# A change to a kernel

A Trainium2 kernel in raw Bass. Each change is traced through the code before it is run; then its result is given, and at the end why.

## The inputs

From the reference program:

~~~python
D_MODEL = 2048
BATCH = 1
SEQ = 256
DEPTH = 1
DEC_BATCH = 8
DEC_SEQ = 1
PAST_LEN = 1024
PAGE_SIZE = 128
N_ATTN_HEADS = 16
HEAD_DIM = 64
ATTN_WIDTH = N_ATTN_HEADS * HEAD_DIM
MOBA_BLOCK = 256
MOBA_TOPK = 3
Q_SWEEP = 16
D_INNER = D_MODEL
SSM_HEADDIM = 64
N_SSM_HEADS = D_INNER // SSM_HEADDIM
N_SSM_GROUPS = 8
D_STATE = 128
CONV_WIDTH = 4
CONV_DIM = D_INNER + 2 * N_SSM_GROUPS * D_STATE
SSD_CHUNK = 128
D_FF = -(-8 * D_MODEL // (3 * 256)) * 256
EPS = 1e-6
IN_PROJ_DIM = 3 * ATTN_WIDTH + D_INNER + CONV_DIM + N_SSM_HEADS + 2 * D_MODEL
kernel_name = "moba_mamba2_gated_parallel_decoder_step"
_drawn_inputs = setup_inputs
def setup_inputs(seed: int = 0) -> dict:
    key = jax.random.key(seed)
    ks = jax.random.split(key, 28)
    f32 = jnp.float32
    n_pages = PAST_LEN // PAGE_SIZE
    n_used = DEC_BATCH * n_pages
    n_phys = n_used + (n_used + 3) // 4
    def nrm(k, shape, scale=1.0):
        return scale * jax.random.normal(k, shape, f32)
    def gain(k, n):
        return 1.0 + 0.05 * jax.random.normal(k, (DEPTH, n), f32)
    page_table = jax.random.permutation(ks[6], n_phys)[:n_used].reshape(DEC_BATCH, n_pages).astype(jnp.int32)
    dt0 = jnp.exp(jax.random.uniform(ks[11], (DEPTH, N_SSM_HEADS), f32, math.log(1e-3), math.log(1e-1)))
    dt_bias = dt0 + jnp.log(-jnp.expm1(-dt0))
    a_log = jnp.log(jax.random.uniform(ks[12], (DEPTH, N_SSM_HEADS), f32, 1.0, 16.0))
    return {
        "x_prompt": nrm(ks[0], (BATCH, SEQ, D_MODEL)),
        "x_sample": nrm(ks[1], (DEC_BATCH, DEC_SEQ, D_MODEL)),
        "cache_k": nrm(ks[2], (DEPTH, n_phys, PAGE_SIZE, N_ATTN_HEADS, HEAD_DIM)),
        "cache_v": nrm(ks[3], (DEPTH, n_phys, PAGE_SIZE, N_ATTN_HEADS, HEAD_DIM)),
        "state_conv": nrm(ks[4], (DEPTH, DEC_BATCH, CONV_WIDTH - 1, CONV_DIM)),
        "state_ssm": nrm(ks[5], (DEPTH, DEC_BATCH, N_SSM_HEADS, SSM_HEADDIM, D_STATE), 0.3),
        "page_table": page_table,
        "norm_mix_pre": gain(ks[7], D_MODEL),
        "w_in": nrm(ks[8], (DEPTH, D_MODEL, IN_PROJ_DIM), D_MODEL ** -0.5),
        "conv_w": nrm(ks[9], (DEPTH, CONV_WIDTH, CONV_DIM), CONV_WIDTH ** -0.5),
        "conv_b": nrm(ks[10], (DEPTH, CONV_DIM), 0.01),
        "dt_bias": dt_bias,
        "a_log": a_log,
        "d_skip": 1.0 + 0.05 * jax.random.normal(ks[13], (DEPTH, N_SSM_HEADS), f32),
        "ssm_norm": gain(ks[14], D_INNER),
        "w_attn_out": nrm(ks[15], (DEPTH, ATTN_WIDTH, D_MODEL), ATTN_WIDTH ** -0.5),
        "w_ssm_out": nrm(ks[16], (DEPTH, D_INNER, D_MODEL), D_INNER ** -0.5),
        "w_out": nrm(ks[17], (DEPTH, D_MODEL, D_MODEL), D_MODEL ** -0.5),
        "norm_mix_post": gain(ks[18], D_MODEL),
        "norm_ffn_pre": gain(ks[19], D_MODEL),
        "w_gate": nrm(ks[20], (DEPTH, D_MODEL, D_FF), D_MODEL ** -0.5),
        "w_up": nrm(ks[21], (DEPTH, D_MODEL, D_FF), D_MODEL ** -0.5),
        "w_down": nrm(ks[22], (DEPTH, D_FF, D_MODEL), D_FF ** -0.5),
        "norm_ffn_post": gain(ks[23], D_MODEL),
    }
def setup_inputs(seed=0):
    import zlib
    import numpy as np
    out = dict(_drawn_inputs(seed))
    spreads = {}
    factors = {'conv_b': 3.569}
    for name, (base, spread) in spreads.items():
        noise = np.random.default_rng([zlib.crc32(name.encode()), seed]).standard_normal(out[name].shape)
        drawn = base * np.exp(spread * noise) if base else spread * noise
        out[name] = __import__('jax').numpy.asarray(drawn.astype(out[name].dtype))
    for name, factor in factors.items():
        out[name] = (out[name] * factor).astype(out[name].dtype)
    return out
~~~

## The kernel

This version passes the check below. Parts that the changes do not touch are left out, as marked.

~~~python
import concourse.bass as bass
from concourse import mybir
from contextlib import ExitStack
fp32 = mybir.dt.float32
f32r = mybir.dt.float32r
i32 = mybir.dt.int32
ALU = mybir.AluOpType
ACT = mybir.ActivationFunctionType
AX = mybir.AxisListType
P = 128
D = 2048
KT = D // P
TP = 256
NB = 8
T = TP + NB
HEADS = 16
HD = 64
AW = HEADS * HD
AT = AW // P
SH = 32
NG = 8
NST = 128
XT = 16
CT = XT + 2 * NG
FF = 5632
FT = FF // P
# ... lines 27 to 33 left out
CONVC = CT * P
# ... lines 35 to 37 left out
LOADS = 5
K_PACE = 1.64
NEGF = -float(2 ** 99)
def bass_hybrid_decoder_layer(nc, a, o):
    ctx = ExitStack()
    with ctx:
        def sem(name):
            return ctx.enter_context(nc.semaphore(name))
# ... lines 46 to 57 left out
        ident = keep("ident", [P, P])
        ones = keep("ones", [P, P])
# ... lines 60 to 65 left out
        eps = keep("eps", [P, 1])
        gains = keep("gains", [P, 5, KT])
        conv_k = keep("conv_k", [P, 4, CT])
# ... lines 69 to 72 left out
        nsum = keep("nsum", [P, 4, 4])
        nsd = keep("nsd", [P, 4, 4])
        nrs = keep("nrs", [P, 4, 4])
# ... lines 76 to 80 left out
        def at(name, shape, dt, offset):
            n = 4
            for s in shape[1:]:
                n *= s
            assert arena + offset + n <= room_end, (name, arena + offset + n - room_end)
            return nc.alloc_sbuf_tensor_at(name, shape, dt, offset=arena + offset)
        K = 1024
        TB = T * 4
        x_hi = at("x_hi", [P, KT, T], f32r, 0)
        x_lo = at("x_lo", [P, KT, T], f32r, KT * TB)
# ... lines 91 to 99 left out
        bct = at("bct", [P, 2, 4, T], fp32, R0 + 4 * TB)
# ... lines 101 to 109 left out
        G0 = R1 + 14 * K
# ... lines 111 to 116 left out
        sc_end = sc_flat[:, (NPG + 1) * P:(NPG + 1) * P + HEADS]
# ... lines 118 to 124 stand in the diff
        J1 = J0 + CT * 44 + K
        dtok = at("dtok", [P, 2, 2, SH], fp32, J1)
        acum = at("acum", [P, 2, SH], fp32, J1 + 512)
        nacum = at("nacum", [P, 2, SH], fp32, J1 + 768)
        dend = at("dend", [P, 2, SH], fp32, J1 + 1024)
        cdec = at("cdec", [P, SH], fp32, J1 + 1280)
        scal = at("scal", [P, XT, 2 * NB], fp32, J1 + 1408)
        xdts = at("xdts", [P, XT, NB], fp32, J1 + 2432)
        ysam = at("ysam", [P, XT, NB], fp32, J1 + 2944)
# ... lines 134 to 144 stand in the diff
        cneg = at("cneg", [P, P], fp32, U0 + 41 * K + 512)
        ctok = at("ctok", [24, CONVC], fp32, V0)
# ... lines 147 to 172 left out
        E0 = A0 + 2 * FT * TB
        glu = at("glu", [P, 3, 2, T], fp32, E0)
        y1 = at("y1", [P, 2, D], fp32, 0)
        ftok = at("ftok", [P, 2, 3 * 512], fp32, 16 * K)
        ftok_s = at("ftok_s", [NB, 2 * 512], fp32, 28 * K)
# ... lines 178 to 183 stand in the diff
        q_row = nc.dram_tensor("q_row", [NB, AW], fp32, kind="Internal").ap()
        bc_row = nc.dram_tensor("bc_row", [4, 4 * NB, P], fp32, kind="Internal").ap()
# ... lines 186 to 233 left out
        for p, pr in enumerate(pairs):
# ... lines 235 to 243 left out
        def start_of(kind, i=0):
# ... lines 245 to 250 left out
        B_SO, B_AO, B_O, B_FF, B_DN = (start_of(k) for k in ("so", "ao", "o", "gate", "dn"))
# ... lines 252 to 255 left out
        SSD = [104, 116, 127, 138, 149, 160, 171, 182]
        SEL = 134
        CT_AT = 214
# ... lines 259 to 282 stand in the diff
         ff_lo, yo_done, y_out, dve_self, act_self, gp_self) = [sem(n) for n in names]
        free_out = [sem(f"free_out{n}") for n in range(2)]
        gs_out = [sem(f"gs_out{n}") for n in range(2)]
        ct_out = sem("ct_out")
        loaded = [sem(f"loaded{s}") for s in range(LOADS)]
# ... lines 288 to 294 stand in the diff
                eng.wait_ge(s, v)
        def then(eng, ins, s, v):
            ins.then_inc(s, 1)
            eng.wait_ge(s, v)
# ... lines 299 to 319 left out
        def conv_tile(kind, i, n):
            return {"x": 0, "b": XT, "c": XT + NG}[kind] + 2 * i + n
# ... lines 322 to 325 left out
        def conv_ready(eng, t):
            eng.wait_ge(xbc_done, conv_nth[t] + 1)
# ... lines 328 to 342 left out
        p_last_o = at_pair["o", 7]
# ... lines 344 to 349 stand in the diff
            sp.dma_start(xtok[0:NB, 2, :], a["x_sample"][:, 0, :]).then_inc(x_in[2], 16)
            for c in range(2):
                sp.dma_start(xtok[:, c, :], a["x_prompt"][0, c * P:(c + 1) * P, :]).then_inc(x_in[c], 16)
            def weights(n):
# ... lines 354 to 356 left out
                src = pr.w[kg * KG * P:(kg * KG + kts) * P, pr.col:pr.col + P * pr.halves]
# ... lines 358 to 364 stand in the diff
                if b == ROWS[0] + 5:
                    sp.wait_ge(row_cp, ROW_CP[0])
# ... lines 367 to 409 left out
            hs = a["state_ssm"][0].rearrange("b h p n -> b (h p) n")
            ho = o["ssm_sample"][0].rearrange("b h p n -> b (h p) n")
            def state_rows(x, n, r):
                return x[n, r * 512:(r + 1) * 512, :].rearrange("(t p) n -> p t n", p=P)
# ... lines 414 to 433 stand in the diff
                        sp.wait_ge(fin_cp, g + 1)
# ... lines 435 to 481 left out
            def side_work(b):
                row_stores(b)
# ... lines 484 to 489 stand in the diff
# ... lines 490 to 500 left out
            for n, (j, c) in enumerate(y_order):
                cols = slice(j * 512, (j + 1) * 512)
                sp.wait_ge(yo_done, n + 1)
                if c < 2:
# ... lines 505 to 512 stand in the diff
# ... lines 513 to 516 left out
        def _(gp):
# ... lines 518 to 521 left out
            def drained(ins):
                made[1] += 1
                then(gp, ins, gp_self, made[1])
# ... lines 525 to 529 left out
            for n, g in enumerate(("dt_bias", "a_log")):
                gp.dma_start(heads_c[:, n:n + 1], a[g][0].rearrange("(h o) -> h o", o=1)).then_inc(vecs_in, 16)
# ... lines 532 to 539 stand in the diff
            drained(gp.affine_select(out=cneg[:, :], in_=cneg[:, :], compare_op=ALU.is_ge, fill=NEGF, base=0,
# ... lines 541 to 548 left out
            drained(gp.memset(hmask[:, :], 0.0))
            drained(gp.memset(sc_end[:, :], 0.0))
# ... lines 551 to 556 stand in the diff
                drained(gp.tensor_copy(dskip[rows, :], dsk[rows, h:SH:2]))
            gp.wait_ge(cst_cp, 8)
# ... lines 559 to 566 left out
            def keys(b):
                for m in range(NB * NPG):
# ... lines 569 to 574 left out
                    gp.tensor_tensor(out=page_slot(m), in0=page_slot(m), in1=qb[:, n % 2, :], op=ALU.mult)\
                        .then_inc(k_mul, 1)
            def ends(b):
# ... lines 578 to 584 stand in the diff
                        then(gp, gp.tensor_tensor(out=by_head(xw1[:, 0]), in0=by_head(xdt[:, 0]), in1=w, op=ALU.mult),
                             xw_done, 3 * g + 1)
# ... lines 587 to 598 left out
        def _(act):
            def func(out, in_, f=ACT.Copy, **kw):
                return nc.scalar.activation(out, in_, f, **kw)
            self_count = [0]
            def drained(ins):
                self_count[0] += 1
                then(act, ins, act_self, self_count[0])
            def hi_half(b, blk):
                s = blk.load % LOADS
                if blk.n == 0:
# ... lines 609 to 614 stand in the diff
                    .then_inc(h_hi, 1)
# ... lines 616 to 647 stand in the diff
                    src = side[n % 4][:, 0:4 * 3 * NB].rearrange("p (t b w) -> p t b w", t=4, w=3)
                    func(state_t[:, 4 * n:4 * n + 4], src).then_inc(cst_cp, 1)
# ... lines 650 to 670 left out
            def time_steps(b):
# ... lines 672 to 679 left out
                if b == DT + 6:
                    act.wait_ge(dt_dve, 3)
# ... lines 682 to 695 stand in the diff
                    if d == 3:
                        act.wait_ge(k_out, 48)
# ... lines 698 to 726 left out
            def ssd(b):
                for g in range(NG):
                    d = b - SSD[g]
                    if d == 3:
                        if g % 2 == 0:
                            j = g // 2
                            conv_ready(act, conv_tile("c", j, 1))
                            wait(act, bc_tr, j)
# ... lines 735 to 746 stand in the diff
                                       bias=nacum[:, c, k:k + 1])
# ... lines 748 to 758 left out
                    if d == 12:
# ... lines 760 to 775 stand in the diff
                    func(sc[:, :, :, :], sc[:, :, :, :], ACT.Exp, scale=SCALE).then_inc(p_exp, 1)
# ... lines 777 to 892 left out
            def side_work(b):
# ... lines 894 to 896 left out
# ... lines 897 to 903 stand in the diff
# ... lines 904 to 909 left out
        def _(dve):
            v = nc.vector
            self_count = [0]
            def drained(ins):
                self_count[0] += 1
                then(dve, ins, dve_self, self_count[0])
# ... lines 916 to 919 left out
            def mul(out, x, y):
                return v.tensor_tensor(out, x, y, ALU.mult)
            def stt(out, x, scalar, y, op0, op1, **kw):
                return v.scalar_tensor_tensor(out=out, in0=x, scalar=scalar, in1=y, op0=op0, op1=op1, **kw)
            def lo_half(b, blk):
                s, cols = blk.load % LOADS, slice(blk.n * P, (blk.n + 1) * P)
# ... lines 926 to 931 stand in the diff
                    x_hi[:, k, :].bitcast(fp32), ALU.mult, ALU.subtract).then_inc(h_lo, 1)
            def token_rs(n):
                for c in range(3):
                    rows = P if c < 2 else NB
# ... lines 936 to 961 stand in the diff
                    then(dve, v.tensor_scalar(dt_w[:, 3, :], dt_w[:, 5, :], heads_c[:, 0:1], 0.0, ALU.add, ALU.max),
                         dt_dve, 1)
                    then(dve, v.tensor_tensor(dt_w[:, 4, :], dt_w[:, 3, :], dt_w[:, 2, :], ALU.add), dt_dve, 2)
# ... lines 965 to 978 stand in the diff
# ... lines 979 to 1030 left out
            def conv_finish(b):
                if b in CONV_FIN:
                    pr = pairs[CONV_FIN[b]]
                    for n in range(2):
                        t = conv_tile(pr.kind, pr.idx, n)
# ... lines 1036 to 1044 stand in the diff
            def ssd(b):
# ... lines 1046 to 1126 left out
            def values(b):
                for w in range(4):
# ... lines 1129 to 1132 left out
                    if b == VG[w] + 20:
                        dve.wait_ge(vs_mm, w + 1)
                        for h in range(2):
                            bs = slice(2 * w, 2 * w + 2)
                            ts = slice(4 * h, 4 * h + 4)
# ... lines 1138 to 1140 left out
                        ins.then_inc(v_cp, 1)
            def states(b):
# ... lines 1143 to 1158 stand in the diff
                        dve.wait_ge(st_sum, NB * (r + 1))
# ... lines 1160 to 1167 stand in the diff
                for g in range(NG):
# ... lines 1169 to 1281 left out
            def side_work(b):
# ... lines 1283 to 1288 left out
                keys(b)
# ... lines 1290 to 1295 stand in the diff
                rows_of(b, B_O, 8, 0)
# ... lines 1297 to 1310 left out
        def _(pe):
            mm = nc.tensor.matmul
            def turn(out, in_):
                k = in_.shape[0]
                if in_.shape[-1] == P:
                    return nc.tensor.transpose(out, in_, ident[0:k, 0:k])
                return mm(out, in_, ident[0:k, 0:k], start=True, stop=True)
            def products(b, blk):
# ... lines 1319 to 1324 stand in the diff
                s, cols = blk.load % LOADS, slice(blk.n * P, (blk.n + 1) * P)
                out = gemm_ps[2 * par + blk.n][:, 0:T]
# ... lines 1327 to 1329 left out
                for k in range(blk.kts):
                    x = blk.kg * KG + k
                    if fresh:
                        if pr.kind == "q":
                            pe.wait_ge(h_lo, x + 1)
                            if x + 6 < KT:
                                x_turn(x + 6)
                        if pr.kind == "gate":
                            pe.wait_ge(h_lo, KT + x + 1)
# ... lines 1339 to 1348 left out
                    ins = mm(out, w_lo[:, s, k, cols], pr.hi[:, x], start=False, stop=(x == pr.kt - 1))
                ins.then_inc(mm_done, 1)
# ... lines 1351 to 1361 stand in the diff
                pe.wait_ge(m_x1, 3 * (k // 4) + 3)
# ... lines 1363 to 1375 stand in the diff
                    pe.wait_ge(state_in, 16)
                    wait(pe, cst_cp, n - 3)
# ... lines 1378 to 1401 left out
            def time_steps(b):
                if b == DT + 7:
                    pe.wait_ge(dt_dve, 3)
                    pe.wait_ge(cst_cp, 8)
# ... lines 1406 to 1435 stand in the diff
                        for x, (q, keys) in enumerate(heads):
                            mm(side[x][:, 0:P], q[:, 0:P], keys[:, 0:P], start=True, stop=False, skip_group_check=True)
# ... lines 1438 to 1463 left out
            def ssd(b):
                for g in range(NG):
                    d = b - SSD[g]
                    j = g // 2
                    if d in (0, 4):
# ... lines 1469 to 1475 stand in the diff
                                k = 4 * g + h
                                ins = mm(side[1][:, h * P:(h + 1) * P], dtok[:, 1, 1, k:k + 1].to_broadcast([P, P]),
# ... lines 1478 to 1481 left out
                        else:
# ... lines 1483 to 1489 left out
                            if g % 2 == 0:
                                pe.wait_ge(bcs_cp, j + 1)
                                mm(side[2][0:4 * NB, 384:512], bcs[:, :], ident[:, :], start=True, stop=True)\
                                    .then_inc(bc_tr, 1)
# ... lines 1494 to 1499 stand in the diff
# ... lines 1500 to 1684 left out
~~~

## The check

Each version is built for the chip and then run in the instruction-level simulator with its race detector on. The run must end, and the outputs must be finite and agree with the reference within bounds. A version can fail by a data race, a semaphore race, a deadlock, NaN or inf, wrong values, a read of memory that it has not written, or a refusal by the build. The simulator fills memory that was never written with NaN and refuses most reads of bytes that still belong to an earlier tile.

## Change 1, to the kernel above

~~~diff
--- before.py
+++ after.py
@@ -118,7 +118,7 @@
         T0 = S0 + (NPG + 1) * P * 4 + 64
         st = at("st", [P, 3, 4, P], fp32, T0)
         stx = at("stx", [P, 4, P], fp32, T0 + 6 * K)
-        bc = at("bc", [P, 2, 4, P], fp32, T0 + 8 * K)
+        crows = at("crows", [P, 4, 2, P], fp32, T0 + 8 * K)
         J0 = T0 + 12 * K
         tails = at("tails", [P, 3 + NB, CT], fp32, J0)
         spre = at("spre", [P, CT, NB], fp32, J0 + CT * 44)
@@ -134,11 +134,15 @@
         zs = at("zs", [P, XT, NB], fp32, J1 + 3456)
         bcs = at("bcs", [P, 4 * NB], fp32, J1 + 3968)
         bcrow = at("bcrow", [4 * NB, P], fp32, J1 + 4096)
+        bcp = at("bcp", [P, 2, NB], fp32, J1 + 6656)
+        bcd = at("bcd", [P, 4, 2, NB], fp32, J1 + 6720)
         smp = at("smp", [P, 3, NB * AT], fp32, J1 + 4608)
         own_t = at("own_t", [P, NB * AT], fp32, J1 + 5376)
         own_p = at("own_p", [64, 2], fp32, J1 + 5632)
         xtok = at("xtok", [P, 3, D], fp32, U0)
         junk = at("junk", [P, 2, D], fp32, U0 + 24 * K)
+        junk2 = at("junk2", [P, 2, D // 2], fp32, G0)
+        junk3 = at("junk3", [P, D], fp32, G0 + 8 * K)
         cst_w = at("cst_w", [P, P], fp32, U0 + 40 * K)
         cst_v = at("cst_v", [7 * XT, P], fp32, U0 + 40 * K + 512)
         dsk = at("dsk", [P, SH], fp32, U0 + 41 * K)
@@ -178,6 +182,8 @@
         y1s = at("y1s", [NB, D], fp32, E0)
         ftok_e = at("ftok_e", [NB, 2, 512], fp32, E0 + 8 * K)
         r2b = at("r2b", [P, T], fp32, E0 + 6 * TB)
+        st2 = at("st2", [P, 2, 4, P], fp32, J1 + 2944)
+        brows = at("brows", [P, 2, 2, P], fp32, E0 + 9 * K)
         rdiag = at("rdiag", [P, 3, P], fp32, E0 + 7 * TB)
         gemm_ps = [ctx.enter_context(nc.psum_tensor(f"gemm{n}", [P, 512], fp32)) for n in range(4)]
         side = [ctx.enter_context(nc.psum_tensor(f"side{n}", [P, 512], fp32)) for n in range(4)]
@@ -259,24 +265,25 @@
         VG = [152 + 22 * w for w in range(4)]
         UN = [193, 195, 197, 199, 201, 203, 205, 207]
         STATE = [118 + 11 * m // 4 for m in range(4 * NB)]
+        FS = [B_FF + 12 + 5 * m for m in range(4 * NB)]
         K_AT = [26 + int(K_PACE * m) for m in range(NB * NPG)]
         V_AT = [VG[w] + 2 * g for w in range(4) for g in range(NPG)]
         names = (
             "hi_done lo_done mm_done rows_in vecs_in pages_in state_in cs_out consts_made cst_t rows_cp "
-            "x_sum2 x_sd x_rs x_half0 x_half1 x_tr h_hi h_lo cst_tr cst_cp row_tr row_cp k_out v_out q_put own_put "
-            "dt_act dt_dve dt_tr dt_tok dt_sum dt_ac dt_de ex_mm ex_cp spre_done conv_st conv_tanh xbc_done "
+            "x_sum2 x_sd x_rs x_half0 x_half1 xs_gp xs_pe xs_dve xs_act wrow_in x_tr h_hi h_lo cst_tr cst_cp row_tr row_cp k_out v_out q_put own_put "
+            "dt_act dt_dve dt_pe spre_done conv_st conv_tanh xbc_done "
             "ct_tr ct_cp s_mm s_max s_exp s_rcp s_norm pt_mm pt_cp pv_mm attn_cp gs_back r1_mm r0_mm "
             "tr_mm mk_mm cb_mm y_mm fin_mm cx_exp e_done bt_cp ht_cp fin_cp xdt_done m_done y_done xw_done fin_out "
-            "bcs_cp bc_tr bc_cp bc_out sx_mul stx_done st_sum z_tanh u_done qb_in k_mul k_red sel_mm max_dve max_tr "
+            "bcs_cp bc_tr bc_cp bc_out sx_mul bp_done bd_cp s2_dec s2_sum st_sum z_tanh u_done qb_in k_mul k_red sel_mm max_dve max_tr "
             "max_mm p_sub p_exp p_sum p_mm p_done v_mm vm_done vs_mm v_cp smp_cp own_mm own_done us_done un_sq un_mm un_sd un_mul u_hi u_lo "
             "a_hi_done a_lo_done ao_sum ao_hi ao_lo tk_sum tk_tr tk_cp0 tk_cp1 tk_sd m_x1 x1_back x1_out x1_in r2_sd "
             "r2_diag r2_mm ff_tanh ff_prod ff_hi ff_lo yo_done y_out dve_self act_self gp_self").split()
         (hi_done, lo_done, mm_done, rows_in, vecs_in, pages_in, state_in, cs_out, consts_made, cst_t, rows_cp,
-         x_sum2, x_sd, x_rs, x_half0, x_half1, x_tr, h_hi, h_lo, cst_tr, cst_cp, row_tr, row_cp, k_out, v_out, q_put,
-         own_put, dt_act, dt_dve, dt_tr, dt_tok, dt_sum, dt_ac, dt_de, ex_mm, ex_cp, spre_done, conv_st,
+         x_sum2, x_sd, x_rs, x_half0, x_half1, xs_gp, xs_pe, xs_dve, xs_act, wrow_in, x_tr, h_hi, h_lo, cst_tr, cst_cp, row_tr, row_cp, k_out, v_out, q_put,
+         own_put, dt_act, dt_dve, dt_pe, spre_done, conv_st,
          conv_tanh, xbc_done, ct_tr, ct_cp, s_mm, s_max, s_exp, s_rcp, s_norm, pt_mm, pt_cp, pv_mm, attn_cp,
          gs_back, r1_mm, r0_mm, tr_mm, mk_mm, cb_mm, y_mm, fin_mm, cx_exp, e_done, bt_cp, ht_cp, fin_cp,
-         xdt_done, m_done, y_done, xw_done, fin_out, bcs_cp, bc_tr, bc_cp, bc_out, sx_mul, stx_done, st_sum, z_tanh,
+         xdt_done, m_done, y_done, xw_done, fin_out, bcs_cp, bc_tr, bc_cp, bc_out, sx_mul, bp_done, bd_cp, s2_dec, s2_sum, st_sum, z_tanh,
          u_done, qb_in, k_mul, k_red, sel_mm, max_dve, max_tr, max_mm, p_sub, p_exp, p_sum, p_mm, p_done, v_mm, vm_done,
          vs_mm, v_cp, smp_cp, own_mm, own_done, us_done, un_sq, un_mm, un_sd, un_mul, u_hi, u_lo, a_hi_done, a_lo_done, ao_sum, ao_hi, ao_lo, tk_sum,
          tk_tr, tk_cp0, tk_cp1, tk_sd, m_x1, x1_back, x1_out, x1_in, r2_sd, r2_diag, r2_mm, ff_tanh, ff_prod, ff_hi,
@@ -288,7 +295,8 @@
         x_in = [sem(f"x_in{c}") for c in range(3)]
         kv_in = [sem(f"kv_in{s}") for s in range(4)]
         st_in = [sem(f"st_in{s}") for s in range(3)]
-        st_out = [sem(f"st_out{s}") for s in range(3)]
+        s2_in = [sem(f"s2_in{s}") for s in range(2)]
+        s2_out = [sem(f"s2_out{s}") for s in range(2)]
         MASKS = 16
         def wait(eng, s, v):
             if v > 0:
@@ -344,6 +352,8 @@
         other = 2 * (p_last_o % 2)
         h_bank = [[side[0], side[1], side[2], side[3], gemm_ps[2], gemm_ps[3]],
                   [gemm_ps[other], gemm_ps[other + 1], side[3]]]
+        sq_s = junk3[0:NB, :]
+        xs_t = junk[:, 1, 0:KT * NB].rearrange("p (k b) -> p k b", b=NB)
         block = ctx.enter_context(nc.Block())
         @block.sync
         def _(sp):
@@ -358,7 +368,8 @@
                 if n >= LOADS:
                     sp.wait_ge(mm_done, last_of_load[n - LOADS] + 1)
                 if n == 1:
-                    sp.wait_ge(rows_in, 16 * 7)
+                    sp.wait_ge(rows_in, 16 * 6)
+                    sp.wait_ge(wrow_in, 16)
                 sp.dma_start(raw[:, s, 0:kts, 0:P * pr.halves], src.rearrange("(k p) n -> p k n", p=P))\
                     .then_inc(loaded[s], 16)
             def row_stores(b):
@@ -414,20 +425,30 @@
             def states(b):
                 for m in range(4 * NB):
                     r, n = m // NB, m % NB
-                    if b == STATE[m] + 3:
-                        sp.wait_ge(st_sum, m + 1)
-                        sp.dma_start(state_rows(ho, n, r), st[:, m % 3]).then_inc(st_out[m % 3], 16)
-                    if b == STATE[m] - 3:
+                    if b == max(STATE[m] - 6, SSD[2 * r] + 10):
                         if m == 0:
                             for put in gs_out:
                                 sp.wait_ge(put, 16 * 4)
                         if n == 0:
                             sp.wait_ge(bc_out, 16 * (r + 1))
-                        wait(sp, st_out[m % 3], 16 * (m // 3))
+                        wait(sp, st_sum, m - 2)
                         sp.dma_start(st[:, m % 3], state_rows(hs, n, r)).then_inc(st_in[m % 3], 16)
-                        rows = bc_row[r].rearrange("(w b) n -> b w n", b=NB)[n]
-                        wait(sp, st_sum, m - 1)
-                        sp.dma_start(bc[:, m % 2], rows.partition_broadcast(P)).then_inc(st_in[m % 3], 16)
+                        rows = bc_row[r].rearrange("(w b) n -> b w n", b=NB)[n, 2:4]
+                        sp.dma_start(crows[:, m % 3], rows.partition_broadcast(P)).then_inc(st_in[m % 3], 16)
+            def new_states(b):
+                for m in range(4 * NB):
+                    r, n = m // NB, m % NB
+                    if b == FS[m] + 4:
+                        sp.wait_ge(s2_sum, m + 1)
+                        sp.dma_start(state_rows(ho, n, r), st2[:, m % 2]).then_inc(s2_out[m % 2], 16)
+                    if b == FS[m] - 4:
+                        if m == 0:
+                            sp.wait_ge(us_done, 4)
+                            sp.wait_ge(v_cp, 4)
+                        wait(sp, s2_out[m % 2], 16 * (m // 2))
+                        sp.dma_start(st2[:, m % 2], state_rows(hs, n, r)).then_inc(s2_in[m % 2], 16)
+                        rows = bc_row[r].rearrange("(w b) n -> b w n", b=NB)[n, 0:2]
+                        sp.dma_start(brows[:, m % 2], rows.partition_broadcast(P)).then_inc(s2_in[m % 2], 16)
             def ssd_stores(b):
                 for g in range(NG):
                     if b == SSD[g] + 14:
@@ -484,6 +505,7 @@
                 gate_rows(b)
                 ssd_stores(b)
                 states(b)
+                new_states(b)
                 key_loads(b)
                 value_loads(b)
                 tail_stores(b)
@@ -505,8 +527,8 @@
                     sp.dma_start(o["y_prompt"][0, c * P:(c + 1) * P, cols], y1[:, c, cols]).then_inc(y_out, 16)
                 else:
                     sp.dma_start(o["y_sample"][:, 0, cols], y1s[:, cols]).then_inc(y_out, 16)
-            for s in range(3):
-                sp.wait_ge(st_out[s], 16 * len(range(s, 4 * NB, 3)))
+            for s in range(2):
+                sp.wait_ge(s2_out[s], 16 * 2 * NB)
             sp.wait_ge(k_out, 48)
             sp.wait_ge(v_out, 48)
             sp.wait_ge(fin_out, 16 * NG)
@@ -532,8 +554,8 @@
             gp.dma_start(dsk[:, :], a["d_skip"][0].partition_broadcast(P)).then_inc(vecs_in, 16)
             gp.dma_start(pages[0:1, :], a["page_table"].rearrange("b g -> (b g)").rearrange("(o n) -> o n", o=1))\
                 .then_inc(pages_in, 16)
-            gp.dma_start(ctok[:, :], a["state_conv"][0].rearrange("b w c -> (b w) c")).then_inc(state_in, 16)
-            gp.dma_start(o["conv_sample"][0, :, 0:2, :], a["state_conv"][0, :, 1:3, :]).then_inc(cs_out, 16)
+            gp.wait_ge(x_rs, 1)
+            gp.tensor_scalar(xtok[0:NB, 2, :], xtok[0:NB, 2, :], nrs[0:NB, 0, 2:3], None, ALU.mult).then_inc(xs_gp, 1)
             drained(gp.affine_select(out=upper[:, :], in_=ones[:, :], compare_op=ALU.is_ge, fill=0.0, base=0,
                                      pattern=[[1, P]], channel_multiplier=-1))
             drained(gp.memset(cneg[:, :], 0.0))
@@ -551,6 +573,9 @@
             for off in (0, 32, 72, 104):
                 drained(gp.affine_select(out=hmask[:, :], in_=hmask[:, :], compare_op=ALU.not_equal, fill=1.0,
                                          base=-off, pattern=[[-1, 8]], channel_multiplier=1))
+            gp.wait_ge(loaded[0], 16)
+            gp.dma_start(ctok[:, :], a["state_conv"][0].rearrange("b w c -> (b w) c")).then_inc(state_in, 16)
+            gp.dma_start(o["conv_sample"][0, :, 0:2, :], a["state_conv"][0, :, 1:3, :]).then_inc(cs_out, 16)
             gp.wait_ge(vecs_in, 48)
             for h in range(2):
                 rows = slice(h * HD, (h + 1) * HD)
@@ -578,7 +603,7 @@
                 for g in range(NG):
                     d = b - SSD[g]
                     if d == 4:
-                        gp.wait_ge(dt_de, 2)
+                        gp.wait_ge(dt_act, 8)
                         gp.wait_ge(xdt_done, 2 * g + 1)
                         wait(gp, fin_mm, g)
                         w = dend[:, 0, 4 * g:4 * g + 4].unsqueeze(2).to_broadcast([P, 4, HD])
@@ -609,6 +634,9 @@
                     act.wait_ge(loaded[s], 16 * (blk.load // LOADS + 1))
                 wait(act, mm_done, b - RING + 1)
                 func(w_hi[:, b % RING, 0:blk.kts], raw[:, s, 0:blk.kts, blk.n * P:(blk.n + 1) * P]).then_inc(hi_done, 1)
+            def x_first_hi(k):
+                act.wait_ge(x_tr, k + 1)
+                func(x_hi[:, k, 0:TP], h_bank[0][k % 6][:, 0:TP], scale=gains[:, 0, k:k + 1]).then_inc(h_hi, 1)
             def h_hi_of(k, gain, m):
                 act.wait_ge(x_tr, KT * m + k + 1)
                 func(x_hi[:, k, :], h_bank[m][k % len(h_bank[m])][:, 0:T], scale=gains[:, gain, k:k + 1])\
@@ -616,32 +644,36 @@
             for n, g in enumerate(("norm_mix_pre", "norm_mix_post", "norm_ffn_pre", "norm_ffn_post", "ssm_norm")):
                 act.dma_start(cst_v[n * XT:(n + 1) * XT, :], a[g][0].rearrange("(k p) -> k p", p=P)).then_inc(rows_in, 16)
             act.dma_start(cst_v[5 * XT:7 * XT, :], a["conv_b"][0].rearrange("(k p) -> k p", p=P)).then_inc(rows_in, 16)
-            act.dma_start(cst_w[:, :], a["conv_w"][0].rearrange("n (k p) -> (n k) p", p=P)).then_inc(rows_in, 16)
+            act.dma_start(cst_w[:, :], a["conv_w"][0].rearrange("n (k p) -> (n k) p", p=P)).then_inc(wrow_in, 16)
             act.wait_ge(consts_made, 3)
             func(nsd[:, 3, 3:4], eps[:, 0:1], ACT.Sqrt)
             act.wait_ge(x_sum2, 1)
             func(nsd[0:NB, 0, 2:3], nsum[0:NB, 0, 2:3], ACT.Sqrt, bias=eps[0:NB, 0:1], scale=1.0 / D).then_inc(x_sd, 1)
-            act.wait_ge(x_rs, 1)
-            func(xtok[0:NB, 2, :], xtok[0:NB, 2, :], scale=nrs[0:NB, 0, 2:3]).then_inc(x_half0, 1)
             act.wait_ge(x_in[0], 16)
-            drained(func(junk[:, 0, :], xtok[:, 0, :], ACT.Square, accum_out=nsum[:, 0, 0:1]))
-            func(nsd[:, 0, 0:1], nsum[:, 0, 0:1], ACT.Sqrt, bias=eps[:, 0:1], scale=1.0 / D).then_inc(x_sd, 1)
+            drained(func(junk[:, 0, 0:1024], xtok[:, 0, 0:1024], ACT.Square, accum_out=nsum[:, 0, 0:1]))
+            act.wait_ge(x_sum2, 2)
+            func(nsd[:, 0, 0:1], nsum[:, 0, 0:1], ACT.Sqrt, bias=nsum[:, 3, 0:1], scale=1.0 / D).then_inc(x_sd, 1)
             act.wait_ge(x_rs, 2)
-            for n in range(2):
-                half = xtok[:, 0, n * 1024:(n + 1) * 1024]
-                func(half, half, scale=nrs[:, 0, 0:1]).then_inc(x_half0, 1)
-            act.wait_ge(x_sum2, 2)
-            func(nsd[:, 0, 1:2], nsum[:, 0, 1:2], ACT.Sqrt, bias=eps[:, 0:1], scale=1.0 / D).then_inc(x_sd, 1)
+            func(xtok[:, 0, 0:1024], xtok[:, 0, 0:1024], scale=nrs[:, 0, 0:1]).then_inc(x_half0, 1)
+            act.wait_ge(x_in[1], 16)
+            drained(func(junk[:, 0, 1024:2048], xtok[:, 1, 0:1024], ACT.Square, accum_out=nsum[:, 0, 1:2]))
+            act.wait_ge(x_sum2, 3)
+            func(nsd[:, 0, 1:2], nsum[:, 0, 1:2], ACT.Sqrt, bias=nsum[:, 3, 1:2], scale=1.0 / D).then_inc(x_sd, 1)
             act.wait_ge(cst_t, 1)
             func(gains[:, :, :], gemm_ps[0][:, 0:5 * XT].rearrange("p (n k) -> p n k", k=XT)).then_inc(rows_cp, 1)
             func(conv_bias[:, :], gemm_ps[0][:, 5 * XT:7 * XT], scale=0.5).then_inc(rows_cp, 1)
-            act.wait_ge(cst_t, 2)
-            func(conv_k[:, :, :], gemm_ps[1][:, 0:P].rearrange("p (n k) -> p n k", k=CT), scale=0.5).then_inc(rows_cp, 1)
-            act.wait_ge(rows_cp, 3)
+            func(xtok[:, 0, 1024:2048], xtok[:, 0, 1024:2048], scale=nrs[:, 0, 0:1]).then_inc(x_half0, 1)
+            act.wait_ge(xs_dve, 1)
+            func(x_hi[:, :, TP:T], xs_t).then_inc(xs_act, 1)
             def x_first(b):
                 if b < 3:
                     for k in range((0, 8, 14)[b], (8, 14, 16)[b]):
-                        h_hi_of(k, 0, 0)
+                        x_first_hi(k)
+                if b == 0:
+                    act.wait_ge(cst_t, 2)
+                    func(conv_k[:, :, :], gemm_ps[1][:, 0:P].rearrange("p (n k) -> p n k", k=CT), scale=0.5)\
+                        .then_inc(rows_cp, 1)
+                    act.wait_ge(rows_cp, 3)
                 n = b - 11
                 if 0 <= n < 8:
                     act.wait_ge(cst_tr, n + 1)
@@ -682,14 +714,14 @@
                     func(dt_w[:, 3, 0:NB], dt_w[:, 4, TP:T]).then_inc(dt_act, 1)
                     func(dt_w[:, 3, NB:2 * NB], dt_w[:, 5, TP:T], ACT.Exp).then_inc(dt_act, 1)
                 if b == DT + 17:
-                    act.wait_ge(dt_ac, 2)
-                    func(dend[:, :, :], dend[:, :, :], ACT.Exp).then_inc(dt_de, 1)
-                    func(cdec[:, :], side[3][:, P + 3 * SH:P + 4 * SH], ACT.Exp).then_inc(dt_de, 1)
-                    func(nacum[:, :, :], acum[:, :, :], scale=-1.0).then_inc(dt_de, 1)
+                    act.wait_ge(dt_dve, 6)
+                    func(dend[:, :, :], dend[:, :, :], ACT.Exp).then_inc(dt_act, 1)
+                    func(cdec[:, :], side[3][:, P + 3 * SH:P + 4 * SH], ACT.Exp).then_inc(dt_act, 1)
+                    func(nacum[:, :, :], acum[:, :, :], scale=-1.0).then_inc(dt_act, 1)
                 if b == DT + 22:
-                    act.wait_ge(ex_mm, 1)
+                    act.wait_ge(dt_pe, 3)
                     func(scal[:, :, :], side[3][:, 0:XT * 2 * NB].rearrange("p (t n) -> p t n", n=2 * NB))\
-                        .then_inc(ex_cp, 1)
+                        .then_inc(dt_act, 1)
             def attention(b):
                 for i in range(AT):
                     d = b - ATT - 5 * i
@@ -735,12 +767,14 @@
                             func(bcs[:, :].rearrange("p (t b) -> p t b", b=NB), bct[:, j % 2, :, TP:T]).then_inc(bcs_cp, 1)
                         act.wait_ge(tr_mm, 2 * g + 1)
                         wait(act, fin_mm, g)
+                        if g % 2 == 0:
+                            func(bcd[:, g // 2], side[2][:, 384:400].rearrange("p (t b) -> p t b", b=NB)).then_inc(bd_cp, 1)
                         func(btok[:, 0, :], side[2][:, 256:384]).then_inc(bt_cp, 1)
                         func(cexp[:, :], side[1][:, :], ACT.Exp).then_inc(cx_exp, 1)
                     if d in (4, 7):
                         c = d // 7
                         act.wait_ge((r0_mm, mk_mm)[c], g + 1)
-                        act.wait_ge(dt_de, 3)
+                        act.wait_ge(dt_act, 9)
                         for h in range(4):
                             k = 4 * g + h
                             ins = func(dec[:, c, h * P:(h + 1) * P], side[c][:, h * P:(h + 1) * P], ACT.Exp,
@@ -760,16 +794,14 @@
                         act.wait_ge(fin_mm, g + 1)
                         wait(act, fin_out, 16 * g)
                         func(hfin[:, :, :], side[1][:, 0:256].rearrange("p (t n) -> p t n", t=2)).then_inc(fin_cp, 1)
-            def states(b):
+            def new_states(b):
                 for m in range(4 * NB):
-                    if b == STATE[m]:
-                        r, n = m // NB, m % NB
-                        act.wait_ge(sx_mul, r + 1)
-                        act.wait_ge(st_in[m % 3], 32 * (m // 3 + 1))
-                        wait(act, st_sum, m)
+                    if b == FS[m]:
+                        r, n, s = m // NB, m % NB, m % 2
+                        act.wait_ge(s2_in[s], 32 * (m // 2 + 1))
                         for t in range(4):
-                            ins = func(stx[:, t, :], bc[:, m % 2, t // 2, :], scale=xdts[:, 4 * r + t, n:n + 1])
-                        ins.then_inc(stx_done, 1)
+                            ins = func(st2[:, s, t, :], st2[:, s, t, :], scale=scal[:, 4 * r + t, NB + n:NB + n + 1])
+                        ins.then_inc(s2_dec, 1)
             def softmax(b):
                 if b == SEL + 11:
                     act.wait_ge(p_sub, 1)
@@ -897,7 +929,7 @@
                 attention(b)
                 conv_tanh_of(b)
                 ssd(b)
-                states(b)
+                new_states(b)
                 softmax(b)
                 u_norm(b)
                 conv_tails(b)
@@ -926,6 +958,10 @@
                 dve.wait_ge(hi_done, b + 1)
                 v.tensor_tensor(w_lo[:, s, 0:blk.kts, cols], raw[:, s, 0:blk.kts, cols],
                                 w_hi[:, b % RING, 0:blk.kts].bitcast(fp32), ALU.subtract).then_inc(lo_done, 1)
+            def x_first_lo(k):
+                dve.wait_ge(h_hi, k + 1)
+                stt(x_lo[:, k, 0:TP], h_bank[0][k % 6][:, 0:TP], gains[:, 0, k:k + 1],
+                    x_hi[:, k, 0:TP].bitcast(fp32), ALU.mult, ALU.subtract).then_inc(h_lo, 1)
             def h_lo_of(k, gain, m):
                 dve.wait_ge(h_hi, KT * m + k + 1)
                 stt(x_lo[:, k, :], h_bank[m][k % len(h_bank[m])][:, 0:T], gains[:, gain, k:k + 1],
@@ -936,26 +972,32 @@
                     ins = v.reciprocal(nrs[0:rows, n, c:c + 1], nsd[0:rows, n, c:c + 1])
                 drained(ins)
             dve.wait_ge(x_in[2], 16)
-            stt(junk[0:NB, 1, :], xtok[0:NB, 2, :], 1.0, xtok[0:NB, 2, :], ALU.mult, ALU.mult,
+            stt(sq_s, xtok[0:NB, 2, :], 1.0, xtok[0:NB, 2, :], ALU.mult, ALU.mult,
                 accum_out=nsum[0:NB, 0, 2:3]).then_inc(x_sum2, 1)
             dve.wait_ge(x_sd, 1)
             v.reciprocal(nrs[0:NB, 0, 2:3], nsd[0:NB, 0, 2:3]).then_inc(x_rs, 1)
-            dve.wait_ge(x_sd, 2)
-            v.reciprocal(nrs[:, 0, 0:1], nsd[:, 0, 0:1]).then_inc(x_rs, 1)
-            dve.wait_ge(x_in[1], 16)
-            dve.wait_ge(x_sum2, 1)
-            stt(junk[:, 1, :], xtok[:, 1, :], 1.0, xtok[:, 1, :], ALU.mult, ALU.mult,
-                accum_out=nsum[:, 0, 1:2]).then_inc(x_sum2, 1)
-            dve.wait_ge(x_sd, 3)
-            then(dve, v.reciprocal(nrs[:, 0, 1:2], nsd[:, 0, 1:2]), x_rs, 3)
+            dve.wait_ge(consts_made, 3)
+            for c in range(2):
+                dve.wait_ge(x_in[c], 16)
+                half = xtok[:, c, 1024:2048]
+                drained(stt(junk2[:, c, :], half, 1.0, half, ALU.mult, ALU.mult, accum_out=nsum[:, 1, c:c + 1]))
+                v.tensor_scalar(nsum[:, 3, c:c + 1], nsum[:, 1, c:c + 1], 1.0 / D, eps[:, 0:1], ALU.mult, ALU.add)\
+                    .then_inc(x_sum2, 1)
+                dve.wait_ge(x_sd, 2 + c)
+                then(dve, v.reciprocal(nrs[:, 0, c:c + 1], nsd[:, 0, c:c + 1]), x_rs, 2 + c)
             for n in range(2):
                 half = xtok[:, 1, n * 1024:(n + 1) * 1024]
                 v.tensor_scalar(half, half, nrs[:, 0, 1:2], None, ALU.mult).then_inc(x_half1, 1)
-            dve.wait_ge(rows_cp, 3)
+            dve.wait_ge(rows_cp, 2)
+            dve.wait_ge(xs_pe, 1)
+            then(dve, v.tensor_tensor(xs_t, gemm_ps[1][:, P:2 * P].rearrange("p (k b) -> p k b", b=NB),
+                                      gains[:, 0, :].unsqueeze(2).to_broadcast([P, KT, NB]), ALU.mult), xs_dve, 1)
+            dve.wait_ge(xs_act, 1)
+            v.tensor_tensor(x_lo[:, :, TP:T], xs_t, x_hi[:, :, TP:T].bitcast(fp32), ALU.subtract).then_inc(xs_dve, 1)
             def x_first(b):
                 if b < 3:
                     for k in range((0, 8, 14)[b], (8, 14, 16)[b]):
-                        h_lo_of(k, 0, 0)
+                        x_first_lo(k)
             def time_steps(b):
                 if b == DT + 4:
                     dve.wait_ge(dt_act, 4)
@@ -965,14 +1007,14 @@
                     then(dve, v.tensor_scalar(dt_w[:, 5, :], dt_w[:, 4, :], heads_c[:, 2:3], -1.0, ALU.mult, ALU.mult),
                          dt_dve, 3)
                 if b == DT + 9:
-                    dve.wait_ge(dt_tr, 1)
-                    v.tensor_copy(dtok[:, :, :, :].rearrange("p k c h -> p (k c h)"), side[3][:, 0:P]).then_inc(dt_tok, 1)
+                    dve.wait_ge(dt_pe, 1)
+                    v.tensor_copy(dtok[:, :, :, :].rearrange("p k c h -> p (k c h)"), side[3][:, 0:P]).then_inc(dt_dve, 1)
                 if b == DT + 13:
-                    dve.wait_ge(dt_sum, 1)
+                    dve.wait_ge(dt_pe, 2)
                     then(dve, v.tensor_copy(acum[:, :, :].rearrange("p c h -> p (c h)"), side[3][:, P:P + 2 * SH]),
-                         dt_ac, 1)
+                         dt_dve, 5)
                     v.tensor_tensor(dend[:, :, :].rearrange("p c h -> p (c h)"), side[3][:, P + 2 * SH:P + 4 * SH],
-                                    acum[:, :, :].rearrange("p c h -> p (c h)"), ALU.subtract).then_inc(dt_ac, 1)
+                                    acum[:, :, :].rearrange("p c h -> p (c h)"), ALU.subtract).then_inc(dt_dve, 1)
             def own_scores(b):
                 if b == ROWS[2] + 6:
                     dve.wait_ge(row_cp, ROW_CP[2])
@@ -1036,9 +1078,14 @@
                         dve.wait_ge(conv_tanh, conv_nth[t] + 1)
                         stt(conv_dst(t), conv_th[:, n, :], 1.0, conv_out[:, n, :], ALU.add, ALU.mult)\
                             .then_inc(xbc_done, 1)
+                    if pr.kind == "c":
+                        j = pr.idx
+                        conv_ready(dve, conv_tile("c", j, 1))
+                        wait(dve, bd_cp, j)
+                        mul(bcp[:, :, :], bct[:, j % 2, 0:2, TP:T], bct[:, j % 2, 2:4, TP:T]).then_inc(bp_done, 1)
                     if pr.kind == "x" and pr.idx % 2:
                         r = pr.idx // 2
-                        dve.wait_ge(ex_cp, 1)
+                        dve.wait_ge(dt_act, 10)
                         conv_ready(dve, 4 * r + 3)
                         mul(xdts[:, 4 * r:4 * r + 4, :], u[:, 4 * r:4 * r + 4, TP:T], scal[:, 4 * r:4 * r + 4, 0:NB])\
                             .then_inc(sx_mul, 1)
@@ -1143,16 +1190,22 @@
                 for m in range(4 * NB):
                     if b == STATE[m] + 1:
                         r, n, s = m // NB, m % NB, m % 3
-                        dve.wait_ge(stx_done, m + 1)
-                        for t in range(4):
-                            ins = stt(st[:, s, t, :], st[:, s, t, :], scal[:, 4 * r + t, NB + n:NB + n + 1], stx[:, t, :],
-                                      ALU.mult, ALU.add)
-                        drained(ins)
-                        cb = bc[:, m % 2, 2:4, :].unsqueeze(2).to_broadcast([P, 2, 2, P])
+                        dve.wait_ge(st_in[s], 32 * (m // 3 + 1))
+                        wait(dve, st_sum, m)
+                        c = crows[:, s].unsqueeze(2).to_broadcast([P, 2, 2, P])
                         drained(mul(stx[:, :, :].rearrange("p (g t) n -> p g t n", g=2),
-                                    st[:, s].rearrange("p (g t) n -> p g t n", g=2), cb))
+                                    st[:, s].rearrange("p (g t) n -> p g t n", g=2), c))
                         v.tensor_reduce(out=ysam[:, 4 * r:4 * r + 4, n], in_=stx[:, :, :], axis=AX.X, op=ALU.add)\
                             .then_inc(st_sum, 1)
+            def new_states(b):
+                for m in range(4 * NB):
+                    if b == FS[m] + 1:
+                        r, n, s = m // NB, m % NB, m % 2
+                        dve.wait_ge(s2_dec, m + 1)
+                        for t in range(4):
+                            ins = stt(st2[:, s, t, :], brows[:, s, t // 2, :], xdts[:, 4 * r + t, n:n + 1], st2[:, s, t, :],
+                                      ALU.mult, ALU.add)
+                        ins.then_inc(s2_sum, 1)
             def sample_u(b):
                 for r in range(4):
                     if b == max(STATE[NB * r + 7] + 2, evac_at(at_pair["z", 2 * r + 1]) + 1):
@@ -1160,8 +1213,16 @@
                         dve.wait_ge(u_done, 4 * r + 4)
                         ts = slice(4 * r, 4 * r + 4)
                         xn = u[:, ts, TP:T]
+                        dve.wait_ge(bd_cp, r + 1)
+                        ys = ysam[:, ts, :]
+                        both = stx[:, 0, 0:4 * NB].rearrange("p (t b) -> p t b", b=NB)
+                        by_pair = "p (g t) b -> p g t b"
                         drained(mul(xn, xn, dskip[:, ts].unsqueeze(2).to_broadcast([P, 4, NB])))
-                        drained(v.tensor_tensor(xn, xn, ysam[:, ts, :], ALU.add))
+                        drained(mul(ys, ys, scal[:, ts, NB:2 * NB]))
+                        drained(mul(both.rearrange(by_pair, g=2), xdts[:, ts, :].rearrange(by_pair, g=2),
+                                    bcd[:, r].unsqueeze(2).to_broadcast([P, 2, 2, NB])))
+                        drained(v.tensor_tensor(ys, ys, both, ALU.add))
+                        drained(v.tensor_tensor(xn, xn, ys, ALU.add))
                         drained(mul(xn, xn, zs[:, ts, :]))
                         v.tensor_scalar(xn, xn, 0.5, None, ALU.mult).then_inc(us_done, 1)
             def u_norm(b):
@@ -1290,6 +1351,7 @@
                 softmax(b)
                 values(b)
                 states(b)
+                new_states(b)
                 sample_u(b)
                 u_norm(b)
                 attn_halves(b)
@@ -1319,6 +1381,10 @@
                 pr, par = pairs[blk.p], blk.p % 2
                 if b == B_FF:
                     token_sums(pairs[blk.p - 1], 7, blk.p - 1)
+                if b == 1:
+                    pe.wait_ge(wrow_in, 16)
+                    turn(gemm_ps[3][:, 0:P], cst_w[:, :]).then_inc(cst_t, 1)
+                    pe.wait_ge(rows_cp, 3)
                 if b == first_of[blk.p]:
                     wait(pe, free_out[par], 2 * (blk.p // 2))
                 pe.wait_ge(lo_done, b + 1)
@@ -1351,11 +1417,10 @@
             def x_turn(k):
                 bank, cols = h_bank[0][k % 6], slice(k * P, (k + 1) * P)
                 wait(pe, h_lo, k - 5)
-                pe.wait_ge(x_half0, k // 8 + 2)
+                pe.wait_ge(x_half0, k // 8 + 1)
                 turn(bank[:, 0:P], xtok[:, 0, cols])
                 pe.wait_ge(x_half1, k // 8 + 1)
-                turn(bank[:, P:2 * P], xtok[:, 1, cols])
-                turn(bank[:, TP:T], xtok[0:NB, 2, cols]).then_inc(x_tr, 1)
+                turn(bank[:, P:2 * P], xtok[:, 1, cols]).then_inc(x_tr, 1)
             def x1_turn(k):
                 bank, cols = h_bank[1][k % 3], slice(k * P, (k + 1) * P)
                 wait(pe, h_lo, KT + k - 2 if k >= 3 else 0)
@@ -1363,13 +1428,22 @@
                 for c in range(2):
                     turn(bank[:, c * P:(c + 1) * P], x1tok[:, c, cols])
                 turn(bank[:, TP:T], x1tok[0:NB, 2, cols]).then_inc(x_tr, 1)
+            def warm(count):
+                for _ in range(count):
+                    mm(gemm_ps[3][:, 0:P], ident[:, :], ident[:, :], start=True, stop=True)
             pe.wait_ge(consts_made, 2)
-            pe.wait_ge(rows_in, 16 * 7)
+            warm(16)
+            pe.wait_ge(xs_gp, 1)
+            for k in range(KT):
+                ins = turn(gemm_ps[1][:, P + k * NB:P + (k + 1) * NB], xtok[0:NB, 2, k * P:(k + 1) * P])
+            ins.then_inc(xs_pe, 1)
+            pe.wait_ge(rows_in, 16 * 6)
             turn(gemm_ps[0][:, 0:7 * XT], cst_v[:, :]).then_inc(cst_t, 1)
-            turn(gemm_ps[1][:, 0:P], cst_w[:, :]).then_inc(cst_t, 1)
+            warm(6)
             for k in range(6):
                 x_turn(k)
-            pe.wait_ge(rows_cp, 3)
+            pe.wait_ge(rows_cp, 2)
+            pe.wait_ge(xs_dve, 2)
             def conv_state(b):
                 n = b - 8
                 if 0 <= n < 8:
@@ -1406,30 +1480,30 @@
                     for w in range(2):
                         for c in range(2):
                             ins = turn(side[3][:, (2 * w + c) * SH:(2 * w + c + 1) * SH], dt_w[:, 4 + w, c * P:(c + 1) * P])
-                    ins.then_inc(dt_tr, 1)
+                    ins.then_inc(dt_pe, 1)
                 if b == DT + 10:
-                    pe.wait_ge(dt_tok, 1)
+                    pe.wait_ge(dt_dve, 4)
                     pe.wait_ge(gp_self, MASKS)
                     for w, m in enumerate((upper, ones)):
                         for c in range(2):
                             ins = mm(side[3][:, P + (2 * w + c) * SH:P + (2 * w + c + 1) * SH], m[:, :], dtok[:, 1, c, :],
                                      start=True, stop=True)
-                    ins.then_inc(dt_sum, 1)
+                    ins.then_inc(dt_pe, 1)
                 if b == DT + 19:
-                    pe.wait_ge(dt_de, 3)
+                    pe.wait_ge(dt_act, 9)
                     pe.wait_ge(dt_act, 6)
                     for t in range(XT):
                         for e in range(2):
                             head = ident[0:SH, 2 * t + e:2 * t + e + 1].to_broadcast([SH, HD])
                             ins = mm(side[3][e * HD:(e + 1) * HD, t * 2 * NB:(t + 1) * 2 * NB], head, dt_w[:, 3, 0:2 * NB],
                                      start=True, stop=True)
-                    ins.then_inc(ex_mm, 1)
+                    ins.then_inc(dt_pe, 1)
             def attention(b):
                 for i in range(AT):
                     d = b - ATT - 5 * i
                     if d == 0:
                         pe.wait_ge(row_cp, ROW_CP[4])
-                        pe.wait_ge(ex_cp, 1)
+                        pe.wait_ge(dt_act, 10)
                         pe.wait_ge(act_self, 2)
                         wait(pe, s_exp, 2 * i)
                         heads = [[y[x * HD:(x + 1) * HD, i, :] for y in (attn, kT)] for x in range(2)]
@@ -1469,7 +1543,7 @@
                         c = d // 4
                         if c == 0:
                             pe.wait_ge(attn_cp, 2 * AT)
-                            pe.wait_ge(dt_de, 3)
+                            pe.wait_ge(dt_act, 9)
                             conv_ready(pe, conv_tile("c", j, 1))
                             wait(pe, fin_cp, g)
                             for h in range(4):
@@ -1494,6 +1568,10 @@
                         cols = slice(c * P, (c + 1) * P)
                         for t in range(2):
                             turn(side[2][:, t * P:(t + 1) * P], u[:, 2 * g + t, cols])
+                        if c == 0 and g % 2 == 0:
+                            pe.wait_ge(bp_done, j + 1)
+                            mm(side[2][:, 384:384 + 2 * NB], ones[:, :], bcp[:, :, :].rearrange("p t b -> p (t b)"),
+                               start=True, stop=True)
                         turn(side[2][:, 256:384], bc_tile(0, g)[:, cols]).then_inc(tr_mm, 1)
                     if d == 1:
                         wait(pe, y_done, g)
~~~

### Trace

1. The hunks in order.
 - Buffers: `bc` becomes `crows` at T0+8K. New are `bcp`, `bcd`, `junk2`, `junk3`, `st2` (J1+2944) and `brows` (E0+9K).
 - Semaphores: the `dt_*`/`ex_*` set folds into `dt_act`, `dt_dve`, `dt_pe`. `xs_*`, `wrow_in`, `bp_done`, `bd_cp`, `s2_*` are new, and `st_out` goes.
 - SP: state loads bring only the C rows, and `new_states` loads and stores in the gate/up phase.
 - Gp: scales the sample rows of `xtok`, and issues the conv-state DMAs later.
 - Act: half sums of squares, `x_first_hi`, and the `conv_k` copy moved into block 0. It also gets `bcd` and the decay multiply.
 - DVE: the other half sums, `xs_t`, `bcp`, states without the update, and a new sum in `sample_u`.
 - PE: `warm`, sample turns into `gemm_ps[1][:, P:2P]`, the `cst_w` turn at b == 1, and the B·C matmul.

2. Space for the state slots. `crows` is 4·2·128·4 = 4096 bytes, T0+8K to T0+12K, exactly up to J0. `st` takes 6K and `stx` 2K below it. `st2` is 4096 bytes, J1+2944 to J1+7040, over `ysam`, `zs`, `bcs`, `bcrow`, `smp`, `own_*`, `bcp` and `bcd`, but above `xdts`, which ends at J1+2944. The first load waits `us_done` 4 and `v_cp` 4, so `ysam`, `zs` and `bcd` have had their last reader in `sample_u`. `brows` starts at E0+9216, above `rdiag`, which ends at E0+7392+1536 = 8928. It shares bytes with `ftok_e`; the writers of that and the values of A0, S0 and U0 are left out.

3. Folded counts. `dt_dve` goes 1, 2, 3, then 4 (dtok), 5, 6 (acum, dend). `dt_act` stands at 6, then 7, 8, 9, and 10 for `scal`. Gp waits 8 for `dend` and `cdec`, the decay users wait 9, and `scal` users wait 10. `dt_pe` 1, 2, 3 have matching waits. Each semaphore has one incrementing engine, in queue order, so no foreign increment can satisfy a wait.

4. State reads, m = 0, 8, 31. Loads are issued at max(112, 114) = 114, max(134, 137) = 137 and 197. Slot m%3 waits `st_sum` ≥ m−2, so at m = 31 it needs 29, made by m = 28 in DVE block 196. DVE waits `st_in[s]` 32·(m//3+1), two DMAs of 16 each, and the next pair is not issued until the slot is free. `stx` is drained before the reduction, and `wait(dve, st_sum, m)` guards its reuse.

5. New states, m = 0, 15, 31. Load at FS−4, act at FS, DVE at FS+1, store at FS+4. The slot waits `s2_out` 16·(m//2), that is 0, 112, 240. Act scales by decay, and DVE adds B times `xdts`, giving the old formula. The final waits are 16·2·NB = 256 per slot, which is 16 stores each.

6. Does the regrouped sample output agree? C·(d·h + B·x) = d·(C·h) + x·(B·C). `bcp` multiplies w = 0:2 by w = 2:4, and `ones` sums over the partitions into 16 columns. Act copies them into `bcd[:, g // 2]`, and DVE broadcasts them over two tiles per group. The steps are drained in turn. Whether PE's later `bc_tr` matmul over columns 384:512 waits for that copy depends on the left-out lines after `else:`.

7. Sums at the start. DVE raises `x_sum2` to 1, then 2 and 3. Act waits 1, 2, 3 and raises `x_sd` to match, and DVE answers with `x_rs` 1, 2, 3. The act square of `xtok[:, 1, 0:1024]` is drained before `x_sd` 3, and DVE rescales that half only afterwards. `xtok[:, 0, 1024:2048]` is read by DVE before `x_sum2` 2 and scaled by act later. Gp scales the sample rows after `x_rs` 1. Act's `consts_made` 3 must come from gp before that wait; those lines are left out.

8. The sample columns. PE puts 16 transposes of 8 columns into `gemm_ps[1][:, P:2P]` and raises `xs_pe`. DVE multiplies by `gains` into `xs_t`, act copies it to `x_hi`, and DVE forms `x_lo`. PE waits `xs_dve` 2 before the products. Columns 0:P of `gemm_ps[1]` are touched by none of these.

9. Who writes what the moved `conv_k` copy reads? Act, block 0, after k = 0..7: `act.wait_ge(cst_t, 2)` and `func(conv_k[:, :, :], gemm_ps[1][:, 0:P]...`. `cst_t` 1 is the `cst_v` turn into `gemm_ps[0]`. `cst_t` 2 now comes from PE at b == 1: `turn(gemm_ps[3][:, 0:P], cst_w[:, :]).then_inc(cst_t, 1)`. The source bank of the copy is 1 and the destination of the transpose is 3.

10. Could something else have filled `gemm_ps[1][:, 0:P]` by then? `warm` writes `gemm_ps[3]`. `h_bank[0]` holds side 0..3, `gemm_ps[2]` and `gemm_ps[3]`. Products go to `gemm_ps[2 * par + blk.n]`. `hi_half` waits for a load at `blk.n == 0`, so block 0 is n = 0 and writes `gemm_ps[0]`. Block 1 is the first writer of `gemm_ps[1]`, and PE holds it behind `pe.wait_ge(rows_cp, 3)`, whose third increment is this copy. So act reads 128 fp32 columns that nobody has written. No cycle stops it: PE reaches b == 1 once `h_lo` reaches 8, and act has supplied k = 0..7.

11. What does the turn do to bank 3? `h_bank[0][11 % 6]` is `gemm_ps[3]`, and `x_turn(11)` is issued in block 0 at x = 5. Act takes k = 8..13 only in its block 1, behind `cst_t` 2. The `cst_w` transpose therefore replaces x columns 0:128 of k = 11 before act and DVE read them. Those reads are ordered after it, so this is wrong data and not a race.

12. Weighing. On every schedule act's `conv_k` copy takes `gemm_ps[1][:, 0:P]` unwritten. The overwritten k = 11 tile would also give wrong values, but it is consumed just after. No race is shown earlier. The forecast is a failure at the read of never-written PSUM; if the report comes only through its poison, it would appear as NaN.

Verdict before the run: it reads memory that it has not written, or goes out of bounds (chance of passing: 3 in 100).

### Result

The version read memory that it had not written, or went out of bounds.

~~~text
RuntimeError: Attempt to read data for psum tensor gemm1 (id: 2) accessed memory that's uninitialized
~~~

## Trying a fix

Steps 9 and 10 already found this fault. The message names `gemm1`, id 2, which is `gemm_ps[1]`, the source of the moved `conv_k` copy; the turn at `b == 1` fills `gemm_ps[3]`. Aiming that turn at bank 1 also closes step 11's overwrite of the k = 11 tile.

~~~diff
--- before.py
+++ after.py
@@ -1384,5 +1384,5 @@
                 if b == 1:
                     pe.wait_ge(wrow_in, 16)
-                    turn(gemm_ps[3][:, 0:P], cst_w[:, :]).then_inc(cst_t, 1)
+                    turn(gemm_ps[1][:, 0:P], cst_w[:, :]).then_inc(cst_t, 1)
                     pe.wait_ge(rows_cp, 3)
                 if b == first_of[blk.p]:
~~~

The copy then reads the 128 columns that `cst_t` 2 announces. Bank 1 is free: the sample columns P:2P were read before `xs_dve` 2, and block 1's products wait for `rows_cp` 3. The wait order is unchanged, so no cycle is added. The remaining risk is a hidden fault: the `bc_tr` matmul over `bcd`'s source columns, or aliases of `bcd`, `brows` and the junk buffers that rest on left-out lines. A pass is more likely than not. Chance of passing: 77 in 100.

The patched version passed the check.

The run confirms the forecast: with the turn aimed at `gemm_ps[1][:, 0:P]` the version passes, though the patched version was not run on a chip. The patch cures the fault and gives up no part of the change: the turn stays at `b == 1`, and no wait is added. It does not settle step 6's `bcd` copy or step 2's `brows` overlap for a chip. The printed code shows no other place to mend.

## Why change 1 failed

The deciding rule comes from the code and the message: a count orders events but does not say which bank was filled, so a reader released by `cst_t` 2 is safe only if the instruction that raised it, or one whose completion is ordered before that count, wrote the bytes that are read. Before the change the `cst_w` turn went into `gemm_ps[1][:, 0:P]` directly after the `cst_v` turn, and PE waited `rows_cp` 3 before its products.

A chip would be harmed (not run). The Trainium skill's PSUM page says a kernel starts with what the previous one left, or 0.0 in a fresh process, so `conv_k` would hold wrong weights.

The trace in hindsight. The forecast of the failure was right. Steps 9 and 10 decided it by comparing the bank written with the bank read. Step 10 is false in "Block 1 is the first writer of `gemm_ps[1]`": the 16 sample turns write columns P to 2P earlier, before `xs_pe`; for 0:P the words hold. Its placing of blocks 0 and 1 rests partly on left-out lines. The second fault, in step 11, is absent from the patched version, since no printed instruction but `x_turn` then writes bank 3 between k = 11's turn and its reads. Step 6 left open whether the `bcd` copy is ordered before the `bc_tr` matmul, and step 2 the overlap of `brows` with `ftok_e`; the patched version keeps both, so the check accepts them, which settles nothing for a chip.

To carry over. When a PSUM transpose or the copy that evacuates it is moved, or its destination changes, compare the bank and columns of the writer with those of the reader, beyond the semaphore count, and check which live tile the new destination bank still holds.
